# A change to a kernel

A Trainium2 kernel in raw Bass. Each change is traced through the code before it is run; then its result is given, and at the end why.

## The inputs

From the reference program:

~~~python
D_MODEL = 1024
BATCH = 1
SEQ = 512
DEPTH = 2
DEC_BATCH = 8
DEC_SEQ = 1
PAST_LEN = 256
PAGE_SIZE = 128
HEAD_DIM = 64
D_PLE = 256
A_HEADS = 8
A_BRANCHES = ((128, 1), (512, 4), (2048, 16))
A_WIN_MAX = max(w for w, _ in A_BRANCHES)
B_HEADS = 4
B_DK = 64
B_DV = 128
B_GATE_RANK = 16
B_GATE_TAU = 16.0
B_CHUNK = 64
C_HEADS = 16
C_KV_HEADS = 4
C_IDX_HEADS = 8
C_IDX_DIM = 64
C_TOPK_MAX = 256
D_FF = ((8 * D_MODEL + 3 * 256 - 1) // (3 * 256)) * 256
N_BUCKETS = 32
REL_MAX_DIST = A_WIN_MAX
BIAS_HEADS = max(A_HEADS, C_HEADS)
Q_BLOCK = 128
NORM_EPS = 1e-6
N_AB = (DEPTH + 1) // 2
N_C = DEPTH // 2
AB_SPLITS = (A_HEADS * HEAD_DIM, A_HEADS * HEAD_DIM, A_HEADS * HEAD_DIM,
             B_HEADS * B_DK, B_HEADS * B_DK, B_HEADS * B_DV, B_GATE_RANK, B_HEADS * B_DV)
C_SPLITS = (C_HEADS * HEAD_DIM, C_KV_HEADS * HEAD_DIM, C_KV_HEADS * HEAD_DIM,
            C_IDX_HEADS * C_IDX_DIM, C_IDX_DIM, C_IDX_HEADS)
~~~

The reference program's inputs, by name, type and shape:

~~~text
x_prompt: float32 [1, 512, 1024]
x_sample: float32 [8, 1, 1024]
cache_a_k: float32 [1, 8, 256, 8, 64]
cache_a_v: float32 [1, 8, 256, 8, 64]
state_b: float32 [1, 8, 4, 64, 128]
cache_c_k: float32 [1, 20, 128, 4, 64]
cache_c_v: float32 [1, 20, 128, 4, 64]
cache_c_ik: float32 [1, 20, 128, 64]
page_table: int32 [8, 2]
p_prompt: float32 [2, 1, 512, 256]
p_sample: float32 [2, 8, 1, 256]
rel_bias: float32 [32, 16]
g_mix: float32 [2, 1024]
w_in_ab: float32 [1, 1024, 3088]
a_q_norm: float32 [1, 64]
a_k_norm: float32 [1, 64]
b_gate_w2: float32 [1, 16, 256]
b_gate_b: float32 [1, 256]
b_out_norm: float32 [1, 128]
w_out_ab: float32 [1, 1024, 1024]
w_in_c: float32 [1, 1024, 2120]
c_q_norm: float32 [1, 64]
c_k_norm: float32 [1, 64]
c_ik_norm: float32 [1, 64]
w_out_c: float32 [1, 1024, 1024]
g_ffn: float32 [2, 1024]
w_ff1: float32 [2, 1024, 2816]
w_ff3: float32 [2, 1024, 2816]
w_ff2: float32 [2, 2816, 1024]
g_ple: float32 [2, 1024]
w_ple_gate: float32 [2, 1024, 1024]
w_ple_proj: float32 [2, 256, 1024]
~~~

## The kernel

This version passes the check below. Parts that the changes do not touch are left out, as marked.

~~~python
import math
from contextlib import ExitStack
import numpy as np
import concourse.bass as bass
from concourse import mybir
from concourse.alu_op_type import AluOpType as ALU
F32 = mybir.dt.float32
F32R = mybir.dt.float32r
I32 = mybir.dt.int32
ACT = mybir.ActivationFunctionType
AX = mybir.AxisListType
P = 128
# ... lines 13 to 70 left out
def build(nc, a):
# ... lines 72 to 79 left out
    with ctx:
# ... lines 81 to 111 left out
        yA = sb("yA", [P, AB_BLOCKS - 1, NT], scope=sA)
# ... lines 113 to 663 left out
            pool.sem_inc(S("hn_ok"), 2)
# ... lines 665 to 1372 left out
        def _(act):
# ... lines 1374 to 1686 left out
                        act.wait_ge(S("g_vt"), m + 1)
                        act.activation(vb[:, 2 * m:2 * m + 2, :, :],
                                       PS[:, 4 + m, :].rearrange("p (c i e) -> p c i e", c=2, i=2),
                                       ACT.Copy).then_inc(S("g_vc"), 1)
                if n == 13:
                    for i in range(2):
                        act.wait_ge(S("g_d"), i + 1)
                        by_chunk = cum[:, i, :].rearrange("p (c t) -> p c t", t=GC)
                        act.activation(decay[:, i, 0, :], by_chunk[:, :, GC // 2 - 1], ACT.Exp)
                        act.activation(decay[:, i, 1, :], by_chunk[:, :, GC - 1], ACT.Exp)
                        act.activation(zt[:, i, 0:SEQ], zn[:, i, 0:SEQ], ACT.Exp).then_inc(S("g_e1"), 1)
                        act.wait_ge(S("g_e1"), i + 1)
                        act.activation(zn[:, i, 0:SEQ], zn[:, i, 0:SEQ], ACT.Exp, scale=-1.0).then_inc(S("g_e2"), 1)
                    act.activation(eg[:], gs[:], ACT.Exp).then_inc(S("s_eg"), 1)
                if n == 14:
                    for i in range(2):
                        act.wait_ge(S("g_kt"), i + 1)
                        act.activation(kbt[:, i, :, :], PS[:, 4 + i, :].rearrange("p (c d) -> p c d", c=NCH),
                                       ACT.Copy).then_inc(S("g_ktc"), 1)
                if n in (18, 19):
                    for h in range(2 * (n - 18), 2 * (n - 17)):
                        act.wait_ge(S("g_o"), h + 1)
                        act.activation(yA[:, Y_BV + h, 0:SEQ], PS[:, 6 + h % 2, :], ACT.Copy).then_inc(S("g_oc"), 1)
                if n == 19:
                    act.dma_start(a["b_state"], st[:]).then_inc(S("b_out"), 16)
                if 20 <= n < 24:
                    p, par = (n - 20) // 2, n % 2
                    if n == 20:
                        act.wait_ge(S("rows_out"), 64)
                        act.wait_ge(S("g_oc"), 4)
                    head_bias(act, p, par, biasA, 2 * p + par)
                    h = n - 20
                    act.wait_ge(S("y_rs"), 17)
                    if h >= 2:
                        act.wait_ge(S("b_gt"), h - 1)
                    sigmoid(tmp[:, h % 2, :], yA[:, Y_BG + h, :], "b_e", 3 * h)
            def zero_half(par, part):
                other = slice(HD - HD * par, P - HD * par)
                act.activation(qA[part][par][other], zeros_of[other], ACT.Copy, scale=0.0).then_inc(S("zq"), 1)
            def first_staging(n):
                if n == AB_BLOCKS - 2:
                    act.wait_ge(S("b_out"), 16)
                elif n == AB_BLOCKS - 1:
                    act.wait_ge(S("s_kv"), 4)
                    zero_half(0, 1)
                    act.wait_ge(S("s_new"), 4)
                    act.dma_start(a["s_state"], s0[:]).then_inc(S("s_out"), 16)
                    act.wait_ge(S("hn_ok"), 4 + 2 + 2)
                    act.wait_ge(S("act_free"), 2)
                    for k, rows in ((act_hi, slice(0, HD)), (act_lo, slice(HD, P))):
                        act.activation(k[rows, 4:6, 0:SEQ], yA[rows, Y_K:Y_K + 2, 0:SEQ],
                                       ACT.Copy).then_inc(S("k_hi"), 1)
            last_head_rms, last_high = products_in(0, gla, first_staging)
            act.wait_ge(S("act_free"), 4)
            zero_half(1, 1)
            def new_key(b):
                if b >= 2:
                    act.wait_ge(S("s_ks"), b - 1)
                act.activation(key_place(b)[:, :, PAST], yA[:, Y_K:Y_K + 4, SEQ + b], ACT.Copy).then_inc(S("s_kn"), 1)
            def square_b(h):
                if h == 0:
                    act.wait_ge(S("b_o"), 1)
                    act.wait_ge(S("s_out"), 16)
                elif 2 <= h < 4:
                    act.wait_ge(S("b_n"), h - 1)
                if h < 4:
                    act.activation(nb[:, h % 2, :], yA[:, Y_BV + h, 0:SEQ], ACT.Square).then_inc(S("b_sq"), 1)
                else:
                    act.activation(nbs, yA[:, Y_BV:Y_BV + 4, SEQ:NT], ACT.Square).then_inc(S("b_sq"), 1)
            def rms_b(h):
                act.wait_ge(S("b_ss"), h + 1)
                r = nb[:, h % 2, :] if h < 4 else small[:, 96:128]
                act.activation(r, PS[:, 7, 0:512 if h < 4 else 4 * NS], ACT.Ln, bias=vecs[:, V_EPS:V_EPS + 1],
                               scale=1.0 / P).then_inc(S("b_ln"), 1)
                act.wait_ge(S("b_ln"), h + 1)
                act.activation(r, r, ACT.Exp, scale=-0.5).then_inc(S("b_rs"), 1)
            def high_b(h):
                act.activation(act_hi[:, 4 + h, :], yA[:, Y_BV + h, :], ACT.Copy).then_inc(S("b_hi"), 1)
            def sample_a(i):
                if i == 3:
                    last_head_rms()
                elif i == 6:
# ... lines 1769 to 1776 stand in the diff
                    new_key(1)
                if i in (6, 7, 9, 10, 12, 13):
                    new_key(2 + (6, 7, 9, 10, 12, 13).index(i))
                if i in (6, 8, 11, 15, 16):
                    square_b((6, 8, 11, 15, 16).index(i))
                if i in (8, 11, 15, 19, 21):
                    rms_b((8, 11, 15, 19, 21).index(i))
                if i == 17:
                    act.wait_ge(S("sm_sx"), 1)
                    act.activation(psA, PS[:, 6, 0:NK], ACT.Exp, bias=sstA[:, 0:1],
                                   accum_out=sstA[:, 1:2]).then_inc(S("s_e"), 1)
                elif i == 20:
                    act.wait_ge(S("sm_pt"), 1)
                    act.wait_ge(S("sm_pz"), 1)
                    places = pzA.rearrange("p (b m) -> p b m", b=NS)[:, :, 0:P:NS]
                    places = places.rearrange("p b (m t) -> p b m t", t=4)
                    turned = PS[:, 6, 0:2 * P].rearrange("p (k g r t b) -> p b k g r t", k=2, g=2, r=2, t=4)
                    for g in range(2):
                        for kb in range(2):
                            ins = act.activation(places[:, :, 2 * kb:2 * kb + 2, 2 * g:2 * g + 2],
                                                 turned[:, :, kb, g, :, 2 * g:2 * g + 2], ACT.Copy)
                        ins.then_inc(S("sm_ptc"), 1)
                elif i == 28:
                    act.wait_ge(S("t_s"), 24)
                    act.wait_ge(S("b_g"), 5)
                    high_b(0)
                    high_b(2)
            attention(PAIRS_A, BASE_A, xsA, psA3, statA, sample_a)
            act.wait_ge(S("sm_o"), 2)
            for r in range(2):
                rows = slice(HD * r, HD * r + HD)
                act.activation(act_hi[rows, 0:4, SEQ:NT], sample_out_a(r), ACT.Copy).then_inc(S("sm_oh"), 1)
            act.wait_ge(S("t_s"), 32)
            high_b(1)
            high_b(3)
            ffn(0)
            def sample_index(b):
                act.wait_ge(S("d_s"), b + 1)
                if b >= 2:
                    act.wait_ge(S("d_a"), b - 1)
                act.activation(rel8[:, b % 2, :], PS[0:NS, 6, 0:NK], ACT.Relu).then_inc(S("d_r"), 1)
            def indexer(n):
                if n == 2:
                    norm(3)
                for j, (block, _) in enumerate(INDEX_AT):
                    if block == n:
                        index_relu(j)
                for b, (block, _) in enumerate(SAMPLE_AT[:NS]):
                    if block == n:
                        sample_index(b)
                if n in (12, 13):
                    zero_half(n - 12, 1)
                if n == 14:
                    act.wait_ge(S("d_z"), 3)
                    act.wait_ge(S("hn_ok"), 11 + 2)
                    act.activation(kcC[:, :, :, PAST], yC[:, 6:8, SEQ:SEQ + 4].rearrange("p t b -> p b t"),
                                   ACT.Copy).then_inc(S("C_st8"), 1)
                if 13 <= n < 17:
                    if n == 13:
                        act.wait_ge(S("i_a"), 24)
                    p, par = (n - 13) // 2, (n - 13) % 2
                    head_bias(act, p, par, biasC, head_c(p, par))
            def index_relu(j):
                W = P * (2 + j // 4)
                for r in range(2):
                    act.wait_ge(S("i_s"), 2 * j + r + 1)
                    if 2 * j + r >= 4:
                        act.wait_ge(S("i_a"), 2 * j + r - 3)
                    act.activation(reluC[:, (2 * j + r) % 4, 0:W], PS[:, 6 + r, 0:W], ACT.Relu).then_inc(S("i_r"), 1)
            def zero_half(par, part):
                if par == 0:
                    act.wait_ge(S("i_r"), 24)
                    act.wait_ge(S("d_z"), 3)
                other = slice(HD - HD * par, P - HD * par)
                act.activation(qC[part][par][other], zeros_of[other], ACT.Copy, scale=0.0).then_inc(S("zq"), 1)
            def sample_q(T):
                act.wait_ge(S("hn_ok"), 11 + 4 * T + 4 + 2)
                for r in range(2):
                    rows = slice(HD * r, HD * r + HD)
                    by_token = qzC_flat[rows, NS * P * T:NS * P * T + NS * (P + 1)].rearrange("p (b c) -> p b c", c=P + 1)
# ... lines 1857 to 2633 left out
~~~

## The check

Each version is built for the chip and then run in the instruction-level simulator with its race detector on. The run must end, and the outputs must be finite and agree with the reference within bounds. A version can fail by a data race, a semaphore race, a deadlock, NaN or inf, wrong values, a read of memory that it has not written, or a refusal by the build. The simulator fills memory that was never written with NaN and refuses most reads of bytes that still belong to an earlier tile. The race detector takes semaphore waits and drains, with what follows from them, as order. Queue order serves between TensorE's matmuls and transposes, except in the row-tile case below; on another engine it does not order a compute instruction's write after an earlier compute instruction's read, whatever the distance. It also counts as data races, when nothing orders them, two engines on one PSUM bank and 32-partition quadrant, reads included; two matmuls from different row tiles of one tiling mode into one bank and quadrant; and two Pool instructions in which different Q7 cores both read or both write the same 16 partitions, the cores being counted from each operand's start partition. A wait on an engine's compute instruction covers its earlier compute instructions. Most reads of SBUF or PSUM bytes last written under another tensor's name are refused, padding included.

## Change 1, to the kernel above

~~~diff
--- before.py
+++ after.py
@@ -1769,8 +1769,9 @@
                     last_high()
                 elif i == 4:
                     act.wait_ge(S("hn_ok"), 8 + 2)
+                elif i == 18:
                     act.dma_start(a["a_k"], yA[:, Y_K:Y_K + 4, :]).then_inc(S("kv_out"), 16)
-                elif i == 5:
+                elif i == 22:
                     act.dma_start(a["a_v"], yA[:, Y_V:Y_V + 4, :]).then_inc(S("kv_out"), 16)
                 if i == 4:
                     new_key(0)
~~~

### Trace

1. The diff is one hunk in `sample_a(i)`.
 - `elif i == 4:` keeps `act.wait_ge(S("hn_ok"), 8 + 2)` and loses the DMA. A new `elif i == 18:` holds the `a["a_k"]` DMA, which reads `yA[:, Y_K:Y_K + 4, :]` and adds 16 to `kv_out`.
 - `elif i == 5:` becomes `elif i == 22:` for the `a["a_v"]` DMA, which reads `yA[:, Y_V:Y_V + 4, :]` and adds 16 to `kv_out`. Shapes, operands and queue are unchanged.

2. Branch structure. The chain is `if i == 3`, `elif i == 6`, `elif i == 4`, `elif i == 18`, `elif i == 22`. No test repeats an earlier one in the chain, so neither DMA is shadowed. The next statement opens a fresh `if i == 4:` with `new_key(0)` and `new_key(1)`. The `i == 4` arm still has a body, its wait, so the code parses.

3. Are trips 18 and 22 reached? The same callback has arms for `i == 20`, `rms_b` at 19 and 21, and `i == 28`, whose `high_b(0)` raises `b_hi`. The passing kernel therefore depends on trips past 22. Each DMA is issued once, and `kv_out` gains 32 from this pair as before.

4. Are the source bytes ready? The wait `hn_ok >= 10` stands at trip 4, ahead of both DMAs on the same sequencer. At trip 4 the a_k DMA followed it directly, and at trip 5 the a_v DMA followed it too. An earlier wait still orders a later issue, so everything that covered the old places covers trips 18 and 22. No producer wait is removed. `new_key` keeps the wait in front of its reads of `yA[:, Y_K:Y_K + 4, SEQ + b]`.

5. Does a visible instruction overwrite these source blocks between the old and new places?
 - Trips 4 to 13: `new_key(0)` to `new_key(7)` only read the K blocks and write `key_place(b)`.
 - Trips 6 to 16: `square_b` reads `Y_BV` blocks into `nb` or `nbs`.
 - Trips 8 to 21: `rms_b` writes `nb` or `small`.
 - Trip 17 writes `psA`, and trip 20 writes `pzA`.
 - Trip 28 and later: `high_b` writes `act_hi`, another tensor.
 None of these Activation lines writes `Y_K` or `Y_V` blocks of `yA`. Writers on other engines, if any, are in left-out lines.

6. Later reuse of yA's bytes. `yA` belongs to scope `sA`, and a later phase uses `yC`. A tensor placed over `yA` must have its first writer wait for the DMA reads. That waiter is left out. If it waits for the full `kv_out` total, it stays correct wherever the DMAs are issued, because the full count means that both transfers ended. If it relied on something else, the move could matter. The printed lines show no such dependency.

7. Semaphore race. Could `kv_out` become ambiguous? The old code issued the two DMAs with no wait of their own completion between, so a wait of 16 could already have been filled by a mixture. As the Trainium skill's DMA page states, two DMAs in flight on one semaphore fill each other's count, and only the full total is reliable. The new spacing keeps the order and the total, and introduces no third increment.

8. Deadlock. Could Activation, before trip 18 or 22, need something that another engine gives only after `kv_out`? Activation's waits up to there are `s_ks`, `b_o`, `s_out`, `b_n`, `b_ss`, `sm_sx`, `sm_pt`, `sm_pz` and those inside `attention`. A cycle needs an engine that waits on `kv_out` and only behind that wait supplies, directly or through other engines, one of these. No printed line waits on `kv_out`; the waiter is left out. The Activation code itself never waits on it in the printed parts.

9. Neighbours. At trip 18 the DMA stands after the `s_e` activation of trip 17, which writes `psA` and `sstA`, and at trip 22 after `rms_b(4)` of trip 21, which writes `small`. Neither is a DMA operand. The destinations `a_k` and `a_v` have no other printed accesses. HWDGE from Activation is legal for a plain copy between SBUF and DRAM.

10. Weighing. The riskiest new access is the a_v read of `yA` at trip 22, which now runs closer to any reuse of those bytes. The printed lines show no writer of `Y_V`, and its `kv_out` increment with an unchanged total still reports its end. What remains is a left-out `kv_out` wait lying too early on another queue, giving a deadlock, or an unprotected reuse, giving a race. Nothing printed leads to either, so the forecast is a pass.

Verdict before the run: it passes the check (chance of passing: 73 in 100).

### Result

The version passed the check. It also gave the right result on a Trainium2 chip.

## Why change 1 passed

A near version failed with a data race:

~~~text
RaceCondition: Single-core race (core 0)
READ(yA) without proper synchronization with prior op WRITE(yA) which is Pool instruction #128, but this READ is only synchronized with Pool instructions through #126.
Prior Instruction I-1800 :  PL TensorTensor out=[dt.float32@yA_set+11700:[[12480, 128], [1, 260]]] in=[dt.float32@yA_set+11700:[[12480, 128], [1, 260]], dt.float32@rs_set+260:[[1040, 128], [1, 260]]] op=AluOpType.mult  update:S[hn_ok]++1
Current Instruction I-14942 : ACT Activation out=[dt.float32@kcA_set+256:[[2056, 128], [257, 4]]] in=[dt.float32@yA_set+10912:[[12480, 128], [520, 4]], 0, 1, 0] func=ActivationFunctionType.Copy  update:S[s_kn]++1
~~~

From that version to this one:

~~~diff
--- before.py
+++ after.py
@@ -1768,6 +1768,7 @@
                 elif i == 6:
                     last_high()
+                elif i == 4:
+                    act.wait_ge(S("hn_ok"), 8 + 2)
                 elif i == 18:
-                    act.wait_ge(S("hn_ok"), 8 + 2)
                     act.dma_start(a["a_k"], yA[:, Y_K:Y_K + 4, :]).then_inc(S("kv_out"), 16)
                 elif i == 22:
~~~

The move could most easily have broken at `new_key(0)`. It runs at trip 4 and reads `yA[:, Y_K:Y_K + 4, SEQ + b]`, which Pool writes late. The change takes the DMA away from trip 4 but leaves `act.wait_ge(S("hn_ok"), 8 + 2)` under `elif i == 4:`, above the `if i == 4:` that calls `new_key(0)`.

The near version had the wait under `i == 18`, and its message names the pair. I-1800 writes `yA` from 11700 for 260 elements. I-14942 reads four elements at 10912, 11432, 11952 and 12472. The third lies in 11700 to 11959. Pool instruction #128 raises `hn_ok`, and the reader was ordered only through #126. The destination offset 256 and the column 512 fit `PAST` and `SEQ + 0`, so the reader is `new_key(0)`.

The deciding rule comes from the message and the check: a read must be ordered, by a wait, after another engine's write. One wait at trip 4 covers the key reads from trip 4 on and both later DMAs on the same engine. The left-out `kv_out` waiter and any reuse of `yA` raised no fault in the simulator; the chip run also gave the right result.

The trace in hindsight. Step 4 decided it: "`new_key` keeps the wait in front of its reads". The near version's message confirms that this wait matters.

Step 8 is false in its list, "Activation's waits up to there are `s_ks`, `b_o`, `s_out`, `b_n`, `b_ss`, `sm_sx`, `sm_pt`, `sm_pz` and those inside `attention`". The printed callback also waits on `hn_ok` at trip 4 and on `b_ln` in `rms_b`. Neither suggests a cycle.

Step 10 chose the a_v read as riskiest; the failure shown by a run was the K read in `new_key(0)`.

Steps 6, 8 and 10 left open the `kv_out` waiter and the reuse of `yA`. The pass settles both for the simulator: it reported no race and no deadlock.

To carry over. When a DMA is moved to a later trip, check which other reads the wait in front of it also covers; the wait must stay ahead of the earliest of them, here `new_key(0)`.
